# A change to a kernel

A Trainium2 kernel in raw Bass. Each change is traced through the code before it is run; then its result is given, and at the end why.

## The inputs

From the reference program:

~~~python
D_MODEL = 2048
BATCH = 1
SEQ = 512
DEPTH = 1
D_MIX = D_MODEL
W_POOL = D_MIX // 4
W_CONV = D_MIX // 4
W_DSA = D_MIX // 4
W_NSA = D_MIX - W_POOL - W_CONV - W_DSA
HEAD_DIM = 128
POOL_WINDOWS = (2, 4, 8, 16)
N_POOL_GROUPS = len(POOL_WINDOWS)
POOL_GROUP = W_POOL // N_POOL_GROUPS
CONV_WIDTH = 31
DSA_HEADS = W_DSA // HEAD_DIM
IDX_HEADS = 8
IDX_DIM = 64
DSA_TOPK_MAX = 256
NSA_HEADS = W_NSA // HEAD_DIM
NSA_CMP_BLOCK = 32
NSA_CMP_STRIDE = 16
NSA_SEL_BLOCK = 64
NSA_SEL_TOPK = 16
NSA_WINDOW = 512
Q_BLOCK = 128
D_FF = ((8 * D_MODEL + 3 * 256 - 1) // (3 * 256)) * 256
DN_ALPHA = (2 * DEPTH) ** 0.25
DN_BETA = (8 * DEPTH) ** -0.25
ATTN_SCALE = HEAD_DIM ** -0.5
IDX_SCALE = (IDX_HEADS * IDX_DIM) ** -0.5
IN_SIZES = (
    W_POOL,
    W_CONV, W_CONV,
    W_DSA, HEAD_DIM, HEAD_DIM,
    IDX_HEADS * IDX_DIM, IDX_DIM, IDX_HEADS,
    W_NSA,
    HEAD_DIM, HEAD_DIM,
    HEAD_DIM, HEAD_DIM,
    HEAD_DIM, HEAD_DIM,
    NSA_HEADS * 3,
)
def setup_inputs(seed: int = 0) -> dict:
    key = jax.random.key(seed)
    ks = jax.random.split(key, 24)
    L = DEPTH
    def nrm(k, shape, scale):
        return jax.random.normal(k, shape, jnp.float32) * scale
    return {
        'x': nrm(ks[0], (BATCH, SEQ, D_MODEL), 1.0),
        'w_in': nrm(ks[1], (L, D_MODEL, D_IN), D_MODEL ** -0.5),
        'w_out': nrm(ks[2], (L, D_MIX, D_MODEL), D_MIX ** -0.5 * DN_BETA),
        'pool_w': nrm(ks[3], (L, N_POOL_GROUPS, POOL_GROUP, POOL_GROUP), POOL_GROUP ** -0.5),
        'pool_scale': 1.0 + nrm(ks[4], (L, W_POOL), 0.1),
        'conv_w': nrm(ks[5], (L, CONV_WIDTH, W_CONV), CONV_WIDTH ** -0.5),
        'conv_b': nrm(ks[6], (L, W_CONV), 0.02),
        'conv_ln_g': 1.0 + nrm(ks[7], (L, W_CONV), 0.05),
        'conv_ln_b': nrm(ks[8], (L, W_CONV), 0.02),
        'conv_pw_w': nrm(ks[9], (L, W_CONV, W_CONV), W_CONV ** -0.5),
        'conv_pw_b': nrm(ks[10], (L, W_CONV), 0.02),
        'cmp_pos_k': nrm(ks[11], (L, NSA_CMP_BLOCK, HEAD_DIM), 0.1),
        'cmp_pos_v': nrm(ks[12], (L, NSA_CMP_BLOCK, HEAD_DIM), 0.1),
        'cmp_k_w1': nrm(ks[13], (L, NSA_CMP_BLOCK * HEAD_DIM, HEAD_DIM), (NSA_CMP_BLOCK * HEAD_DIM) ** -0.5),
        'cmp_k_w2': nrm(ks[14], (L, HEAD_DIM, HEAD_DIM), HEAD_DIM ** -0.5),
        'cmp_v_w1': nrm(ks[15], (L, NSA_CMP_BLOCK * HEAD_DIM, HEAD_DIM), (NSA_CMP_BLOCK * HEAD_DIM) ** -0.5),
        'cmp_v_w2': nrm(ks[16], (L, HEAD_DIM, HEAD_DIM), HEAD_DIM ** -0.5),
        'ln1_g': 1.0 + nrm(ks[17], (L, D_MODEL), 0.05),
        'ln1_b': nrm(ks[18], (L, D_MODEL), 0.02),
        'ln2_g': 1.0 + nrm(ks[19], (L, D_MODEL), 0.05),
        'ln2_b': nrm(ks[20], (L, D_MODEL), 0.02),
        'w_gate_up': nrm(ks[21], (L, D_MODEL, 2 * D_FF), D_MODEL ** -0.5),
        'w_down': nrm(ks[22], (L, D_FF, D_MODEL), D_FF ** -0.5 * DN_BETA),
    }
def setup_inputs(seed=0):
    import zlib
    import numpy as np
    out = dict(_drawn_inputs(seed))
    spreads = {}
    factors = {'conv_b': 8.0,
     'conv_ln_g': 6.256,
     'conv_ln_b': 24.303,
     'conv_pw_b': 8.0,
     'cmp_pos_k': 8.0,
     'cmp_pos_v': 7.445,
     'cmp_k_w1': 4.116,
     'cmp_k_w2': 4.119,
     'ln1_b': 2.731,
     'ln2_b': 2.875,
     'pool_scale': 3.813}
    for name, (base, spread) in spreads.items():
        noise = np.random.default_rng([zlib.crc32(name.encode()), seed]).standard_normal(out[name].shape)
        drawn = base * np.exp(spread * noise) if base else spread * noise
        out[name] = jnp.asarray(drawn.astype(out[name].dtype))
    for name, factor in factors.items():
        out[name] = (out[name] * factor).astype(out[name].dtype)
    return out
~~~

## The kernel

This version passes the check below. Parts that the changes do not touch are left out, as marked.

~~~python
from contextlib import ExitStack
import numpy as np
import concourse.bass as bass
from concourse import mybir
F32 = mybir.dt.float32
F32R = mybir.dt.float32r
ALU = mybir.AluOpType
ACT = mybir.ActivationFunctionType
AX = mybir.AxisListType
P = 128
SEQ = 512
D_MODEL = 2048
KT = D_MODEL // P
TT = SEQ // P
D_FF = 5632
HEADS = 4
IDX_HEADS, IDX_DIM = 8, 64
TOPK = min(256, SEQ // 4)
CONV_WIDTH = 31
CMP_BLOCK, CMP_STRIDE = 32, 16
N_CMP = (SEQ - CMP_BLOCK) // CMP_STRIDE + 1
# ... lines 22 to 25 left out
SLOPES_DSA = [2.0 ** -(2 * h + 1) for h in range(HEADS)]
SLOPES_NSA = [2.0 ** -(2 * h + 2) for h in range(HEADS)]
MASKED = -1e30
PICKED = -3e38
SLAB = 2048
C_POOL, C_A, C_G, C_DQ, C_IQ, C_IK, C_NQ, C_NG = 0, 512, 1024, 1536, 2304, 2816, 2888, 4168
W_IKW, W_NG = IDX_DIM + IDX_HEADS, 3 * HEADS
N_IDX, N_IKWG, N_CONV, N_POOL, N_QKV = 0, 4, 5, 13, 17
N_IN = 33
# ... lines 35 to 40 left out
CONV_OUT = [S_SPARE, S_CONV, S_CONV + 1, S_CONV + 2]
VEC_ROWS = CONV_WIDTH + 5
V_CB, V_LG, V_LB, V_PB, V_PS = range(CONV_WIDTH, VEC_ROWS)
UNITS = [(S_DQ + h, S_DK, S_DV, SLOPES_DSA[h]) for h in range(HEADS)]
for _h in range(HEADS):
    UNITS += [(S_NQ + _h, S_SK, S_SV, SLOPES_NSA[_h]), (S_NQ + _h, S_WK, S_WV, SLOPES_NSA[_h])]
N_UNITS = len(UNITS)
N_TILES = N_UNITS * TT
# ... lines 49 to 52 left out
TURN_LAG = RING - 1
WEIGH_LAG = TURN_LAG + 2
OUT_LAG = WEIGH_LAG + 1
# ... lines 56 to 58 left out
MIX_ORDER = [0, 1, 4, 5, 6, 7, 2, 3] + list(range(8, 16))
MIX_BANKS = [4, 5, 6, 7, 4, 5, 6, 7]
def head_of(u):
    return u if u < HEADS else HEADS + (u - HEADS) // 2
def closes_head(u):
    return u < HEADS or (u - HEADS) % 2 == 1
def build(nc, x, w_in, w_out, pool_w, pool_scale, conv_w, conv_b, conv_ln_g, conv_ln_b, conv_pw_w,
          conv_pw_b, cmp_pos_k, cmp_pos_v, cmp_k_w1, cmp_k_w2, cmp_v_w1, cmp_v_w2, ln1_g, ln1_b,
          ln2_g, ln2_b, w_gate_up, w_down, out):
    with ExitStack() as ctx:
        def sb(name, shape, dt=F32, where=ctx):
            return where.enter_context(nc.sbuf_tensor(name, shape, dt))
        def sem(name):
            return ctx.enter_context(nc.semaphore(name))
        psum = ctx.enter_context(nc.psum_tensor("psum", [P, 8, SEQ], F32))
        act_hi = sb("act_hi", [P, KT, SEQ], F32R)
        act_lo = sb("act_lo", [P, KT, SEQ], F32R)
        w_hi = sb("w_hi", [P, 2, SLAB], F32R)
        w_lo = sb("w_lo", [P, 2, SLAB], F32R)
        raw = sb("raw", [P, 2, SLAB])
# ... lines 79 to 86 left out
        with mixing:
# ... lines 88 to 97 left out
            iwg = sbm("iwg", [P, TT, W_IKW + W_NG])
# ... lines 99 to 116 left out
        h_hi = sb("h_hi", [P, 4, SEQ], F32R, feed)
        h_lo = sb("h_lo", [P, 4, SEQ], F32R, feed)
# ... lines 119 to 130 left out
        cmp_pT = blk[0:N_CMP, :, :].rearrange("c a b -> c (a b)").rearrange("c (h s) -> c h s", h=HEADS)
        spare_slot = (h_hi[:, :, :].rearrange("p k n -> p (k n)"), h_lo[:, :, :].rearrange("p k n -> p (k n)"))
        late_hi = [act_hi[:, 4 * c:4 * c + 4, :].rearrange("p k n -> p (k n)") for c in range(2)]
        late_lo = [act_lo[:, 4 * c:4 * c + 4, :].rearrange("p k n -> p (k n)") for c in range(2)]
        raw_loaded = [sem(f"raw_loaded{i}") for i in range(2)]
        aux_used = sem("aux_used")
        split_begun = sem("split_begun")
        hi_done = sem("hi_done")
        split_done = sem("split_done")
        slab_done = sem("slab_done")
# ... lines 141 to 183 left out
        cmp_t_ready = sem("cmp_t_ready")
        qk_done = sem("qk_done")
        scored = sem("scored")
        max_ready = sem("max_ready")
        exp_done = sem("exp_done")
        inv_ready = sem("inv_ready")
        prob_ready = sem("prob_ready")
        tr_done = sem("tr_done")
        pt_ready = sem("pt_ready")
# ... lines 193 to 198 stand in the diff
        ln_loaded = sem("ln_loaded")
        tile_done = sem("tile_done")
        tile_added = sem("tile_added")
        var_ready = sem("var_ready")
        std_done = sem("std_done")
        rstd_ready = sem("rstd_ready")
# ... lines 205 to 218 left out
        win = w_in[0].rearrange("(k p) n -> p k n", p=P)
# ... lines 220 to 224 left out
        N_AUX = 6
        FF0 = N_IN + N_OUT
        TILES0 = 8
        def copied(eng, n):
            eng.wait_ge(bank_free[n % 2], n // 2 + 1)
        def tile_ready(eng, group, slab, i):
            if i < TT - 1:
                eng.wait_ge(tile_done, group * (TT - 1) + (i + 1))
            else:
                eng.wait_ge(slab_done, slab + 1)
        def affine_count(i, half):
            return 1 if half == 0 else i + 2
        def aux_slot(a):
            return (N_IN + a) % 2
        block = ctx.enter_context(nc.Block())
        @block.sync
        def _(sp):
            def load(slot, src, shape_k):
                dst = raw[:, slot, 0:shape_k * (SLAB // shape_k)].rearrange("p (k n) -> p k n", k=shape_k)
# ... lines 244 to 252 stand in the diff
            rows = ((conv_w[0], 0, CONV_WIDTH), (conv_b, V_CB, 1), (conv_ln_g, V_LG, 1),
                    (conv_ln_b, V_LB, 1), (conv_pw_b, V_PB, 1), (pool_scale, V_PS, 1))
            for src, at, n in rows:
                nc.sync.dma_start(sel[at:at + n, 0:SEQ], src).then_inc(small_loaded, 16)
            nc.sync.dma_start(sel[0:CMP_BLOCK, SEQ:SEQ + P], cmp_pos_k[0]).then_inc(small_loaded, 16)
            nc.sync.dma_start(sel[CMP_BLOCK:2 * CMP_BLOCK, SEQ:SEQ + P], cmp_pos_v[0]).then_inc(small_loaded, 16)
            nc.sync.dma_start(w2[:, 0, :], cmp_k_w2[0]).then_inc(small_loaded, 16)
            nc.sync.dma_start(w2[:, 1, :], cmp_v_w2[0]).then_inc(small_loaded, 16)
            for n in (2, 3):
                sp.wait_ge(split_done, n - 1)
                load(n % 2, win[:, :, C_IQ + n * P:C_IQ + (n + 1) * P], KT)
            sp.wait_ge(split_done, N_IKWG - 1)
            ikwg = raw[:, 0, 0:KT * (W_IKW + W_NG)].rearrange("p (k n) -> p k n", k=KT)
            nc.sync.dma_start(ikwg[:, :, 0:W_IKW], win[:, :, C_IK:C_IK + W_IKW]).then_inc(raw_loaded[0], 16)
            nc.sync.dma_start(ikwg[:, :, W_IKW:], win[:, :, C_NG:C_NG + W_NG]).then_inc(raw_loaded[0], 16)
            with sp.Fori(0, 4) as c:
                sp.wait_ge(split_done, 2 * c + (N_CONV - 1))
                load(1, win[:, :, bass.ds(c * P + C_G, P)], KT)
                sp.wait_ge(split_done, 2 * c + N_CONV)
                load(0, win[:, :, bass.ds(c * P + C_A, P)], KT)
            def pairs(count, first, column):
                with sp.Fori(0, count) as c:
                    sp.wait_ge(split_done, 2 * c + (first - 1))
                    load(1, win[:, :, bass.ds(c * (2 * P) + column, P)], KT)
                    sp.wait_ge(split_done, 2 * c + first)
                    load(0, win[:, :, bass.ds(c * (2 * P) + (column + P), P)], KT)
# ... lines 279 to 281 left out
            for a in range(N_AUX):
                if a < 2:
                    sp.wait_ge(split_done, N_IN - 1 + a)
                else:
                    sp.wait_ge(aux_used, a - 1)
                slot = (N_IN + a) % 2
                if a < 4:
                    w1 = (cmp_k_w1, cmp_v_w1)[a // 2][0].rearrange("(l d) h -> d l h", d=P)
                    load(slot, w1[:, 16 * (a % 2):16 * (a % 2) + 16, :], 16)
                elif a == 5:
                    load(slot, conv_pw_w[0].rearrange("(k p) n -> p k n", p=P), 4)
                else:
                    nc.sync.dma_start(raw[:, slot, 0:4 * P].rearrange("p (g d) -> p g d", g=4),
                                      pool_w[0].rearrange("g c d -> c g d")).then_inc(raw_loaded[slot], 16)
            for m in range(2):
                sp.wait_ge((pool_done, pw_done)[m], 4)
                load((m + 1) % 2, wout[:, 4 * m:4 * m + 4, 0:SEQ], 4)
            for m in range(2, 4):
                sp.wait_ge(split_done, N_IN + m - 1)
                load((m + 1) % 2, wout[:, 4 * m:4 * m + 4, 0:SEQ], 4)
            sp.wait_ge(mix_split, 16)
# ... lines 303 to 305 left out
            with sp.Fori(1, 4) as n:
                for kq in range(4):
                    sp.wait_ge(split_done, 4 * n + (N_IN + kq - 1))
                    load((kq + 1) % 2, wout[:, 4 * kq:4 * kq + 4, bass.ds(n * SEQ, SEQ)], 4)
            def gate_up(first, chunk):
                for u in range(2):
                    sp.wait_ge(split_done, first + (u - 1))
                    load((u + 1) % 2, wgu[:, :, bass.ds(chunk * P + u * D_FF, P)], KT)
            def down(first, group):
                for n in range(4):
                    sp.wait_ge(split_done, first + (n - 1))
                    load((n + 1) % 2, wdown[:, bass.ds(group * 4, 4), n * SEQ:(n + 1) * SEQ], 4)
            gate_up(FF0, 0)
            sp.wait_ge(split_done, FF0 + 2)
# ... lines 320 to 334 left out
            def store(i, ready, blocks):
                sp.wait_ge(y_ready[i], ready)
                cols = slice(blocks[0] * SEQ, (blocks[-1] + 1) * SEQ)
# ... lines 338 to 344 left out
        def _(pool):
# ... lines 346 to 349 left out
            def split(slot, loads, n, words=SLAB, dst=None, used=-1):
                hi, lo = dst or (w_hi[:, slot, 0:words], w_lo[:, slot, 0:words])
                pool.wait_ge(raw_loaded[slot], loads)
                if used == -1 and not (isinstance(n, int) and n < 2):
                    used = n - 1
                if not (isinstance(used, int) and used <= 0):
                    pool.wait_ge(slab_done, used)
                nc.gpsimd.sem_inc(split_begun, 1)
                nc.gpsimd.tensor_scalar(hi, raw[:, slot, 0:words], 1.0, 1.0, ALU.mult, ALU.mult)\
                    .then_inc(hi_done, 1)
# ... lines 360 to 366 stand in the diff
            nc.gpsimd.affine_select(out=dist[:, :], in_=dist[:, :], compare_op=ALU.is_ge, fill=MASKED,
                                    base=SEQ - P, pattern=[[-1, SEQ]], channel_multiplier=1).then_inc(const_ready, 1)
            nc.gpsimd.iota(cmp_dist[:, :], pattern=[[-P, TT], [CMP_STRIDE, N_CMP]], base=CMP_BLOCK - 1,
                           channel_multiplier=-1, allow_small_or_imprecise_dtypes=True).then_inc(const_ready, 1)
            pool.wait_ge(const_ready, 4)
            nc.gpsimd.affine_select(out=cmp_dist[:, :], in_=cmp_dist[:, :], compare_op=ALU.is_ge, fill=MASKED,
                                    base=-(CMP_BLOCK - 1), pattern=[[P, TT], [-CMP_STRIDE, N_CMP]],
                                    channel_multiplier=1).then_inc(const_ready, 1)
            nc.gpsimd.memset(later[:, :], 0.0).then_inc(const_ready, 1)
            nc.gpsimd.memset(ones[:, :], 1.0 / SEQ).then_inc(const_ready, 1)
            nc.gpsimd.memset(eps[:, :], LN_EPS).then_inc(const_ready, 1)
            nc.gpsimd.iota(inv_count[:, :], pattern=[[1, 16]], base=1, channel_multiplier=0,
                           allow_small_or_imprecise_dtypes=True).then_inc(const_ready, 1)
            pool.wait_ge(const_ready, 6)
# ... lines 381 to 394 stand in the diff
                inv = row_inv[:, g % RING:g % RING + 1]
                pool.wait_ge(inv_ready, g + 1)
                if u < HEADS:
                    ins = nc.gpsimd.tensor_scalar(p, p, inv, 1.0, ALU.mult, ALU.mult)
                else:
                    col = W_IKW + 3 * ((u - HEADS) // 2) + 1 + (u - HEADS) % 2
                    ins = nc.gpsimd.tensor_scalar(p, p, inv, iwg[:, i, col:col + 1], ALU.mult, ALU.mult)
                ins.then_inc(prob_ready, 1)
            def split_piece(m, c):
                slot, cols = (m + 1) % 2, slice(c * SLAB // 4, (c + 1) * SLAB // 4)
                n_piece = 4 * m + c + 1
                if c == 0:
                    pool.wait_ge(raw_loaded[slot], (even, odd)[slot] + 16)
                    pool.wait_ge(slab_done, N_IN)
                nc.gpsimd.tensor_scalar(w_hi[:, slot, cols], raw[:, slot, cols], 1.0, 1.0,
                                        ALU.mult, ALU.mult).then_inc(piece_hi, 1)
                pool.wait_ge(piece_hi, n_piece)
                nc.gpsimd.tensor_tensor(w_lo[:, slot, cols], raw[:, slot, cols],
                                        w_hi[:, slot, cols].bitcast(F32), ALU.subtract).then_inc(piece_lo, 1)
                if c == 3:
                    pool.wait_ge(piece_lo, n_piece)
                    nc.gpsimd.sem_inc(hi_done, 1)
                    nc.gpsimd.sem_inc(split_done, 1)
            pool.wait_ge(gates_ready, 1)
            for g in range(N_TILES):
# ... lines 420 to 423 left out
            def split_pairs(first, end):
                with pool.Fori(first, end) as c:
                    split(1, c * 16 + (odd + 16), 2 * c + N_IN)
                    split(0, c * 16 + (even + 16), 2 * c + (N_IN + 1))
            def apply_gain(i, half):
                pool.wait_ge(xn_ready, affine_count(i, half))
                nc.gpsimd.tensor_tensor(acc[:, i, :], acc[:, i, :], ln_g[:, :], ALU.mult).then_inc(gained_pool, 1)
            def add_bias(i, done):
# ... lines 432 to 435 left out
                for h in range(2):
                    cols = slice(h * D_MODEL // 2, (h + 1) * D_MODEL // 2)
# ... lines 438 to 441 left out
            split(1, odd + 16 * ff_pair, FF0 - 2)
            split(0, even + 16 * ff_pair, FF0 - 1, dst=spare_slot, used=0)
            split(0, even + 16 * (ff_pair + 1), FF0, used=FF0 - 2)
            split(1, odd + 16 * (ff_pair + 1), FF0 + 1, used=FF0)
# ... lines 446 to 448 left out
            n_late = N_IN + 2 * (pairs - 1)
            for c, loads in ((0, odd + 16 * pairs), (1, even + 16 * pairs)):
                split(1 - c, loads, n_late + c, dst=(late_hi[c], late_lo[c]), used=n_late - 2)
# ... lines 452 to 455 left out
        def _(pe):
            def passes(out_ap, stat_hi, stat_lo, mov_hi, mov_lo, first, last):
                nc.tensor.matmul(out_ap, stat_hi, mov_hi, start=first, stop=False)
                nc.tensor.matmul(out_ap, stat_hi, mov_lo, start=False, stop=False)
                return nc.tensor.matmul(out_ap, stat_lo, mov_hi, start=False, stop=last)
            pe.wait_ge(ident_ready, 1)
            def turn_x(i):
                pe.wait_ge(x_loaded[i], 16)
                for q in range(4):
# ... lines 465 to 467 left out
                    for k in range(4):
                        mm = nc.tensor.transpose(psum[:, 2 + g % 6, k * P:(k + 1) * P],
                                                 x_nat[:, i, (4 * q + k) * P:(4 * q + k + 1) * P], ident[:, :])
                    mm.then_inc(xt_done, 1)
            def feature_slab(bank, slot, ready, m=P):
                pe.wait_ge(split_done, ready)
                for k in range(KT):
                    cols = slice(k * m, (k + 1) * m)
                    mm = passes(psum[0:m, bank, :], w_hi[:, slot, cols], w_lo[:, slot, cols],
                                act_hi[:, k, :], act_lo[:, k, :], k == 0, k == KT - 1)
                return mm
            def proj_slab(n, m=P, free=None):
# ... lines 480 to 482 left out
                feature_slab(parity, parity, n + 1, m).then_inc(slab_done, 1)
            def proj_pairs(first, count):
                with pe.Fori(0, count) as c:
                    for b in (1, 0):
                        pe.wait_ge(bank_free[b], c + ((first - 1) // 2 + (1 - b)))
                        feature_slab(b, b, 2 * c + (first + 2 - b)).then_inc(slab_done, 1)
            half_toks = SEQ // 2
            turn_x(0)
# ... lines 491 to 499 stand in the diff
                    if half == 0 and k in (KT // 2 - 1, 3 * KT // 4 - 1):
                        turn_x(2 if k < KT // 2 else 3)
            mm.then_inc(slab_done, 1)
            proj_slab(1)
            proj_slab(2, free=1)
            proj_slab(3, free=1)
            proj_slab(N_IKWG, m=W_IKW + W_NG, free=2)
# ... lines 507 to 512 left out
            proj_pairs(N_CONV, 2)
            width = W_IKW + W_NG
            copied(pe, N_IKWG)
            for i in range(TT):
                mm = nc.tensor.transpose(psum[:, 6, i * width:(i + 1) * width],
                                         proj[0:width, S_IKWG, i * P:(i + 1) * P], ident[0:width, 0:width])
            mm.then_inc(iwg_t, 1)
            pe.wait_ge(ik_dup, 16)
            for e in range(3 * IDX_HEADS):
# ... lines 522 to 524 left out
                half = slice(64 * (h % 2), 64 * (h % 2) + 64)
                keys = proj[0:64, S_IKWG, 0:(i + 1) * P] if h % 2 == 0 else ik_high[:, 0:(i + 1) * P]
                nc.tensor.matmul(psum[:, 2 + e % 4, 0:(i + 1) * P], proj[half, S_IQ + h // 2, i * P:(i + 1) * P],
                                 keys, start=True, stop=True).then_inc(logit_done, 1)
            proj_pairs(N_CONV + 4, 11)
            pe.wait_ge(channel_sum, 1)
            nc.tensor.matmul(psum[:, 2, :], ones[:, :], tmp_a, start=True, stop=True).then_inc(mean_done, 1)
            proj_pairs(N_CONV + 26, 1)
            pe.wait_ge(channel_sum, 2)
            nc.tensor.matmul(psum[:, 3, :], ones[:, :], squares[:, 0, :], start=True, stop=True).then_inc(var_done, 1)
            for v, slot in enumerate((S_DV, S_SV, S_WV)):
                copied(pe, SLAB_OF[slot])
                for j in range(TT):
                    mm = nc.tensor.transpose(psum[:, 4 + v, j * P:(j + 1) * P], proj[:, slot, j * P:(j + 1) * P],
                                             ident[:, :])
# ... lines 540 to 546 stand in the diff
            for a in range(4):
                slot, kv = aux_wait(a), a // 2
                pe.wait_ge(blk_ready, 2 * kv + 2)
                for l in range(16):
                    row = 16 * (a % 2) + l
                    mm = nc.tensor.matmul(psum[:, kv, 0:N_CMP], raw[:, slot, l * P:(l + 1) * P],
                                          blk[:, kv, row * CMP_BLOCK:row * CMP_BLOCK + N_CMP],
                                          start=row == 0, stop=row == CMP_BLOCK - 1)
                mm.then_inc(aux_used, 1)
            def mix_product(m):
                bank, chunk = MIX_BANKS[m], MIX_ORDER[m]
                if m >= 4:
                    pe.wait_ge(mix_split, m - 3)
                if chunk < 4:
                    pe.wait_ge(pool_in, chunk + 1)
                    nc.tensor.matmul(psum[:, bank, :], raw[:, pool_slot, chunk * P:(chunk + 1) * P],
                                     proj[:, S_POOL + chunk, :], start=True, stop=True).then_inc(pool_done, 1)
                    return
                for c in range(4):
                    at = c * SEQ + (chunk - 4) * P
                    mm = nc.tensor.matmul(psum[:, bank, :], raw[:, pw_slot, at:at + P], proj[:, CONV_OUT[c], :],
                                          start=c == 0, stop=c == 3)
                mm.then_inc(pw_done, 1)
            def scores(g):
                q, k, _, _ = UNITS[g // TT]
                i = g % TT
                if g >= 2:
                    pe.wait_ge(scored, g - 1)
# ... lines 575 to 598 left out
            for e in range(HEADS * TT):
                h, i = e // TT, e % TT
                mm = nc.tensor.matmul(psum[:, 0, e * N_CMP:(e + 1) * N_CMP],
                                      proj[:, S_NQ + h, i * P:(i + 1) * P], cmp_kT[:, :], start=True, stop=True)
            mm.then_inc(cmp_logit, 1)
# ... lines 604 to 606 left out
            def turn(g):
                i = g % TT
                pe.wait_ge(prob_ready, g + 1)
                if g < 2:
                    pe.wait_ge(mix_split, 6)
                else:
                    pe.wait_ge(pt_ready, g - 1)
                for j in range(i + 1):
                    mm = nc.tensor.transpose(psum[:, 4 + g % 2, j * P:(j + 1) * P],
                                             proj[:, T_SLOTS[g % RING], j * P:(j + 1) * P], ident[:, :])
                mm.then_inc(tr_done, 1)
            def weigh(u):
                v = UNITS[u][2]
                o = head_of(u)
                opens = u < HEADS or (u - HEADS) % 2 == 0
                pe.wait_ge(pt_ready, TT * (u + 1))
                if opens:
                    pe.wait_ge(mix_split, max(7 + o, 8))
                for j in range(TT):
                    mm = nc.tensor.matmul(psum[:, 6 + o % 2, j * P:SEQ], proj[:, v, j * P:(j + 1) * P],
                                          pt[:, u % 2, 4 * j * P:4 * j * P + (TT - j) * P],
                                          start=opens and j == 0, stop=u < HEADS and j == TT - 1)
                if u >= HEADS and closes_head(u):
                    pe.wait_ge(cmp_t_ready, HEADS)
# ... lines 631 to 637 stand in the diff
                    turn(g - TURN_LAG)
                if g >= WEIGH_LAG and (g - WEIGH_LAG) % TT == TT - 1:
                    weigh((g - WEIGH_LAG) // TT)
                if g == HEADS * TT:
                    pe.wait_ge(cmp_prob, 1)
                    for h in range(HEADS):
                        if h >= 2:
                            pe.wait_ge(cmp_t_ready, h - 1)
                        for i in range(TT):
                            e = h * TT + i
                            mm = nc.tensor.matmul(psum[0:N_CMP, h % 2, i * P:(i + 1) * P],
# ... lines 649 to 679 stand in the diff
                    e = 4 * i + q
                    if e >= 6:
                        pe.wait_ge(x1_lo, e - 5)
                    elif e >= 4:
                        pe.wait_ge(tile_added, TILES0 + 12 + (e - 2) + 1)
                    for k in range(4):
# ... lines 686 to 709 stand in the diff
                    pe.wait_ge(hid_ready, free)
                for u in range(2):
                    feature_slab(4 + 2 * (j % 2) + u, (u + 1) % 2, first + (u + 1)).then_inc(slab_done, 1)
# ... lines 713 to 720 stand in the diff
                toks = slice(half * half_toks, (half + 1) * half_toks)
                for v in range(2):
                    u = 1 - v if half == 0 else v
                    pe.wait_ge(split_done, FF0 + 1 + v)
                    for k in range(KT):
                        cols = slice(k * P, (k + 1) * P)
                        mm = passes(psum[:, 4 + u, toks], w_hi[:, 1 - u, cols], w_lo[:, 1 - u, cols],
                                    act_hi[:, k, toks], act_lo[:, k, toks], k == 0, k == KT - 1)
                        if half == 0 and v == 1 and k in (KT // 2 - 1, 3 * KT // 4 - 1):
                            turn_x1(2 if k < KT // 2 else 3)
                    if half == 1:
                        mm.then_inc(slab_done, 1)
# ... lines 733 to 742 left out
            first = 12 * last + FF0 + 8
            added = 16 * last + TILES0 + 16
            def token_tile(bank, i, w_h, w_l, ks):
                toks = slice(i * P, (i + 1) * P)
                for k in ks:
                    cols = slice(k * SEQ, (k + 1) * SEQ)
                    out_ap = psum[:, bank, :]
                    nc.tensor.matmul(out_ap, h_hi[:, k, toks], w_h[:, cols], start=k == 0, stop=False)
                    nc.tensor.matmul(out_ap, h_lo[:, k, toks], w_h[:, cols], start=False, stop=False)
                    mm = nc.tensor.matmul(out_ap, h_hi[:, k, toks], w_l[:, cols], start=False, stop=k == 3)
                return mm
            for n in range(2):
                slot = (n + 1) % 2
                pe.wait_ge(split_done, first + n + 1)
                for ks in ((0, 1, 2), (3,)):
                    pe.wait_ge(hid_lo, 4 * last + ks[-1] + 1)
                    for i in range(TT):
                        if ks[0] == 0:
                            pe.wait_ge(tile_added, added + 4 * n - 4 + i + 1)
                        mm = token_tile(i, i, w_hi[:, slot, :], w_lo[:, slot, :], ks)
                        if ks[0] == 3:
                            mm.then_inc(tile_done if i < TT - 1 else slab_done, 1)
            for i in range(TT):
                for n in (2, 3):
                    pe.wait_ge(split_done, first + n + 1)
                    if n == 2:
                        pe.wait_ge(tile_added, added + 4 + i + 1)
                    token_tile(4 * (n - 2) + i, i, late_hi[n - 2], late_lo[n - 2], range(4))\
                        .then_inc(tile_done if i < TT - 1 else slab_done, 1)
        @block.scalar
        def _(act):
            for i in range(TT):
                for q in range(4):
                    g = 4 * i + q
                    act.wait_ge(xt_done, g + 1)
                    nc.scalar.copy(act_hi[:, 4 * q:4 * q + 4, i * P:(i + 1) * P],
                                   psum[:, 2 + g % 6, :].rearrange("p (k s) -> p k s", k=4)).then_inc(xt_hi, 1)
            def copy_out(n, slot, scale=1.0, rows=P):
                act.wait_ge(slab_done, n + 1)
                nc.scalar.activation(proj[0:rows, slot, :], psum[0:rows, n % 2, :], ACT.Copy,
                                     scale=scale).then_inc(bank_free[n % 2], 1)
            def conv_gate(c):
                n = N_CONV + 2 * c
                act.wait_ge(slab_done, n + 1)
# ... lines 787 to 790 left out
            copy_out(N_IKWG, S_IKWG, rows=W_IKW + W_NG)
            copied(act, N_IKWG)
# ... lines 793 to 796 left out
            nc.scalar.activation(iwg[:, :, W_IKW:], iwg[:, :, W_IKW:], ACT.Sigmoid).then_inc(gates_ready, 1)
# ... lines 798 to 808 left out
            for s in range(14):
# ... lines 810 to 812 left out
                elif 6 <= s < 10:
# ... lines 814 to 828 left out
            for v, slot in enumerate((S_DV, S_SV, S_WV)):
# ... lines 830 to 835 left out
            def mix_high(m):
                chunk, product = MIX_ORDER[m], psum[:, MIX_BANKS[m], :]
                if chunk < 4:
                    act.wait_ge(pool_done, chunk + 1)
                    nc.scalar.activation(act_hi[:, chunk, :], product, ACT.Copy,
                                         scale=vecs[:, chunk, V_PS:V_PS + 1]).then_inc(mix_hi, 1)
                else:
                    act.wait_ge(pw_done, chunk - 3)
                    nc.scalar.activation(act_hi[:, chunk, :], product, ACT.Identity,
# ... lines 845 to 866 left out
            for h in range(HEADS):
                cols = slice(h * TT * N_CMP, (h + 1) * TT * N_CMP)
                nc.scalar.activation(cmp_p[:, cols], cmp_p[:, cols], ACT.Exp, scale=SLOPES_NSA[h])\
                    .then_inc(cmp_exp, 1)
            def turned(g):
# ... lines 872 to 875 left out
                dst = pt[:, u % 2, :].rearrange("p (b s) -> p b s", s=P)[:, i:i + 3 * i + 1:3, :]
                nc.scalar.copy(dst, psum[:, 4 + g % 2, 0:(i + 1) * P].rearrange("p (b s) -> p b s", s=P))\
                    .then_inc(pt_ready, 1)
            def head_out(u):
                if closes_head(u):
                    o = head_of(u)
                    act.wait_ge(pv_done, u + 1)
                    nc.scalar.copy(act_hi[:, MIX_ORDER[8 + o], :], psum[:, 6 + o % 2, :]).then_inc(mix_hi, 1)
            for g in range(TURN_LAG, N_TILES + OUT_LAG):
                if TURN_LAG <= g < N_TILES + TURN_LAG:
                    turned(g - TURN_LAG)
                if RING <= g < N_TILES:
# ... lines 888 to 890 left out
            def deviation(i, half):
                act.wait_ge(var_ready, TT * half + i + 1)
                nc.scalar.activation(std[:, i:i + 1], moments[:, i, 1:2], ACT.Sqrt, bias=eps[:, :])\
                    .then_inc(std_done, 1)
            def normal(i, half):
                act.wait_ge(rstd_ready, TT * half + i + 1)
                nc.scalar.activation(acc[:, i, :], acc[:, i, :], ACT.Identity, bias=shift[:, i:i + 1],
                                     scale=rstd[:, i:i + 1]).then_inc(xn_ready, 1)
            def x1_high(i):
                for q in range(4):
                    e = 4 * i + q
                    act.wait_ge(x1_t, e + 1)
                    nc.scalar.copy(act_hi[:, 4 * q:4 * q + 4, i * P:(i + 1) * P],
# ... lines 904 to 915 left out
            def gate(j, q, slab):
                act.wait_ge(slab_done, slab + 1)
# ... lines 918 to 920 left out
            def hidden_hi(j, q):
                act.wait_ge(hid_ready, q + 1)
                nc.scalar.copy(h_hi[:, j % 4, :], hid[:, j % 2, :]).then_inc(hid_hi, 1)
# ... lines 924 to 927 left out
            with act.Fori(0, FF_GROUPS - 1) as g:
# ... lines 929 to 932 left out
                act.wait_ge(slab_done, g * 12 + (FF0 + 14))
# ... lines 934 to 945 left out
        def _(ve):
# ... lines 947 to 951 left out
            for i in range(TT):
                for q in range(4):
                    g = 4 * i + q
                    here = (slice(None), slice(4 * q, 4 * q + 4), slice(i * P, (i + 1) * P))
                    ve.wait_ge(xt_hi, g + 1)
                    nc.vector.tensor_tensor(act_lo[here], psum[:, 2 + g % 6, :].rearrange("p (k s) -> p k s", k=4),
                                            act_hi[here].bitcast(F32), ALU.subtract).then_inc(xt_lo, 1)
# ... lines 959 to 965 left out
            def conv_value(c):
                n = N_CONV + 2 * c + 1
                copied(ve, n - 1)
                ve.wait_ge(slab_done, n + 1)
                nc.vector.tensor_tensor(proj[:, S_CONV + c, :], psum[:, n % 2, :], proj[:, S_CONV + c, :],
                                        ALU.mult).then_inc(bank_free[n % 2], 1)
# ... lines 972 to 974 left out
            nc.vector.tensor_copy(iwg[:, :, :].rearrange("p i w -> p (i w)"), psum[:, 6, 0:TT * (W_IKW + W_NG)])\
                .then_inc(iwg_ready, 1)
            ve.wait_ge(iwg_ready, 1)
            nc.vector.tensor_scalar(iwg[:, :, IDX_DIM:W_IKW], iwg[:, :, IDX_DIM:W_IKW], IDX_SCALE, None, ALU.mult)\
                .then_inc(iwg_ready, 1)
            ve.wait_ge(iwg_ready, 2)
            for e in range(3 * IDX_HEADS):
# ... lines 982 to 986 left out
                if h > 0:
                    ve.wait_ge(relu_used, e)
                    nc.vector.scalar_tensor_tensor(out=score, in0=relu_ring[:, e % 6, 0:w], scalar=weight,
                                                   in1=score, op0=ALU.mult, op1=ALU.add).then_inc(relu_used, 1)
                else:
                    nc.vector.tensor_scalar(score, relu_ring[:, e % 6, 0:w], weight, None, ALU.mult)\
# ... lines 993 to 996 left out
            for i in range(1, TT):
# ... lines 998 to 1005 left out
                link(nc.vector.tensor_scalar(score, score, 0.5 * PICKED, MASKED, ALU.is_gt, ALU.mult))
# ... lines 1007 to 1023 left out
            for g in range(4):
# ... lines 1025 to 1029 left out
                for s in range(g + 1):
                    step, dst = 2 ** s, bufs[s % 2]
# ... lines 1032 to 1034 left out
                win = 2 ** (g + 1)
# ... lines 1036 to 1047 left out
            for c in range(4):
                y = proj[:, CONV_OUT[c], :]
                nc.vector.tensor_tensor(y, y, psum[:, 2, :], ALU.subtract).then_inc(centred, 1)
# ... lines 1051 to 1058 left out
            for kv, slot in enumerate((S_CK, S_CV)):
                copied(ve, SLAB_OF[slot])
                src = proj[:, slot, :].rearrange("p (c b) -> p b c", b=CMP_STRIDE)
                dst = blk[:, kv, :].rearrange("p (l c) -> p l c", c=CMP_BLOCK)
# ... lines 1063 to 1072 left out
            for c in range(4):
                y = proj[:, CONV_OUT[c], :]
                nc.vector.tensor_tensor(y, y, rstd_conv, ALU.mult).then_inc(normed, 1)
            def mix_lo(m, bank, **affine):
                lo, hi = act_lo[:, MIX_ORDER[m], :], act_hi[:, MIX_ORDER[m], :].bitcast(F32)
# ... lines 1078 to 1083 left out
                ins.then_inc(mix_split, 1)
# ... lines 1085 to 1090 left out
            def add_distance(g):
# ... lines 1092 to 1100 left out
                nc.vector.tensor_tensor_reduce(out=proj[:, T_SLOTS[g % RING], 0:w], in0=psum[:, 2 + g % 2, 0:w], in1=d,
                                               scale=1.0, scalar=PICKED, op0=ALU.add, op1=ALU.max,
                                               accum_out=row_max[:, g % RING:g % RING + 1]).then_inc(scored, 1)
                ve.wait_ge(scored, g + 1)
                nc.vector.tensor_scalar(neg_max[:, g % RING:g % RING + 1], row_max[:, g % RING:g % RING + 1], 0.1 * MASKED,
                                        -UNITS[u][3], ALU.max, ALU.mult).then_inc(max_ready, 1)
# ... lines 1107 to 1141 left out
            def compressed_probs():
                ve.wait_ge(cmp_exp, HEADS)
# ... lines 1144 to 1149 left out
                nc.vector.tensor_tensor(rows, rows, cmp_r[:, :].unsqueeze(2).to_broadcast([P, 16, N_CMP]),
                                        ALU.mult).then_inc(cmp_prob, 1)
            ve.wait_ge(gates_ready, 1)
            for g in range(RING, N_TILES + LO_LAG):
# ... lines 1154 to 1163 left out
                if g == HEADS * TT:
                    for h in range(HEADS):
                        ve.wait_ge(cmp_t, h + 1)
                        nc.vector.tensor_copy(cmp_pT[:, h, :], psum[0:N_CMP, h % 2, :]).then_inc(cmp_t_ready, 1)
            def add_out(n, i):
                cols = acc[:, i, n * SEQ:(n + 1) * SEQ]
                tile_ready(ve, n, N_IN + 4 * n + 3, i)
                nc.vector.scalar_tensor_tensor(out=cols, in0=cols, scalar=ALPHA, in1=psum[:, 4 * (n % 2) + i, :],
                                               op0=ALU.mult, op1=ALU.add).then_inc(tile_added, 1)
                ve.wait_ge(tile_added, TILES0 + 4 * n + i + 1)
                link(nc.vector.bn_stats(stats[:, i, n, :], cols))
            def add_down(group, slab, n, i, with_stats=False):
                cols = acc[:, i, n * SEQ:(n + 1) * SEQ]
                tile_ready(ve, group * 4 + (4 + n), slab + n, i)
                nc.vector.tensor_tensor(cols, cols, psum[:, i, :], ALU.add).then_inc(tile_added, 1)
                if with_stats:
                    ve.wait_ge(tile_added, group * 16 + (TILES0 + 16 + 4 * n + i + 1))
# ... lines 1181 to 1184 left out
            def rstd_of(i, half):
                ve.wait_ge(std_done, TT * half + i + 1)
# ... lines 1187 to 1190 left out
            def gain(i, half):
                ve.wait_ge(xn_ready, affine_count(i, half))
                nc.vector.tensor_tensor(acc[:, i, :], acc[:, i, :], ln_g[:, :], ALU.mult).then_inc(gained, 1)
# ... lines 1194 to 1201 left out
            def scale_and_shift(i, cols, count, done):
                ve.wait_ge(rstd_ready, count)
                y = acc[:, i, cols]
                nc.vector.scalar_tensor_tensor(out=y, in0=y, scalar=rstd[:, i:i + 1], in1=ln_b[:, cols],
                                               op0=ALU.mult, op1=ALU.add).then_inc(done[i], 1)
            def x1_split(i):
                for q in range(4):
# ... lines 1209 to 1211 left out
                    nc.vector.tensor_tensor(act_lo[here],
                                            psum[:, X1_BANKS[e % 6], :].rearrange("p (k s) -> p k s", k=4),
                                            act_hi[here].bitcast(F32), ALU.subtract).then_inc(x1_lo, 1)
# ... lines 1215 to 1238 left out
            def hidden(j, q, slab):
                ve.wait_ge(slab_done, slab + 1)
# ... lines 1241 to 1243 left out
                nc.vector.tensor_tensor(hid[:, j % 2, :], psum[:, 5 + 2 * (j % 2), :], silu_g[:, j % 2, :],
                                        ALU.mult).then_inc(hid_ready, 1)
            def hidden_lo(j, q):
                ve.wait_ge(hid_hi, q + 1)
                nc.vector.tensor_tensor(h_lo[:, j % 4, :], hid[:, j % 2, :], h_hi[:, j % 4, :].bitcast(F32),
                                        ALU.subtract).then_inc(hid_lo, 1)
# ... lines 1250 to 1269 left out
            slab = 12 * last + FF0 + 8
# ... lines 1271 to 1275 left out
            added = 16 * last + TILES0 + 16 + 8
            def add_late(i, n):
                if i < TT - 1:
                    ve.wait_ge(tile_done, finished + 2 * i + (n - 2) + 1)
                else:
                    ve.wait_ge(slab_done, slab + n + 1)
                cols = acc[:, i, n * SEQ:(n + 1) * SEQ]
                nc.vector.tensor_tensor(cols, cols, psum[:, 4 * (n - 2) + i, :], ALU.add).then_inc(tile_added, 1)
                ve.wait_ge(tile_added, added + 2 * i + (n - 2) + 1)
# ... lines 1285 to 1316 left out
~~~

## The check

Each version is built for the chip and then run in the instruction-level simulator with its race detector on. The run must end, and the outputs must be finite and agree with the reference within bounds. A version can fail by a data race, a semaphore race, a deadlock, NaN or inf, wrong values, a read of memory that it has not written, or a refusal by the build. The simulator fills memory that was never written with NaN and refuses most reads of bytes that still belong to an earlier tile. The race detector takes semaphore waits and drains, with what follows from them, as order. Queue order serves between TensorE's matmuls and transposes, except in the row-tile case below; on another engine it does not order a compute instruction's write after an earlier compute instruction's read, whatever the distance. It also counts as data races, when nothing orders them, two engines on one PSUM bank and 32-partition quadrant, reads included; two matmuls from different row tiles of one tiling mode into one bank and quadrant; and two Pool instructions in which different Q7 cores both read or both write the same 16 partitions, the cores being counted from each operand's start partition. A wait on an engine's compute instruction covers its earlier compute instructions. Most reads of SBUF or PSUM bytes last written under another tensor's name are refused, padding included.

## Change 1, to the kernel above

~~~diff
--- before.py
+++ after.py
@@ -193,6 +193,9 @@
         pv_done = sem("pv_done")
         mix_hi = sem("mix_hi")
         mix_split = sem("mix_split")
+        half_loaded = [sem(f"half_loaded{i}") for i in range(2)]
+        half_hi = sem("half_hi")
+        half_lo = sem("half_lo")
         piece_hi = sem("piece_hi")
         piece_lo = sem("piece_lo")
         resid_loaded = sem("resid_loaded")
@@ -244,9 +247,12 @@
                 nc.sync.dma_start(dst, src).then_inc(raw_loaded[slot], 16)
             def x_tile(i):
                 nc.sync.dma_start(x_nat[:, i, :], x_dram[:, i, :]).then_inc(x_loaded[i], 16)
-            load(0, win[:, :, C_IQ:C_IQ + P], KT)
             x_tile(0)
             x_tile(1)
+            for h in range(2):
+                dst = raw[:, 0, h * (SLAB // 2):(h + 1) * (SLAB // 2)].rearrange("p (k n) -> p k n", n=P)
+                nc.sync.dma_start(dst, win[:, h * (KT // 2):(h + 1) * (KT // 2), C_IQ:C_IQ + P])\
+                    .then_inc(half_loaded[h], 16)
             x_tile(2)
             x_tile(3)
             load(1, win[:, :, C_IQ + P:C_IQ + 2 * P], KT)
@@ -360,7 +366,17 @@
                 pool.wait_ge(hi_done, n + 1)
                 nc.gpsimd.tensor_tensor(lo, raw[:, slot, 0:words], hi.bitcast(F32), ALU.subtract)\
                     .then_inc(split_done, 1)
-            split(0, 16, 0)
+            for h in range(2):
+                cols = slice(h * (SLAB // 2), (h + 1) * (SLAB // 2))
+                pool.wait_ge(half_loaded[h], 16)
+                nc.gpsimd.tensor_scalar(w_hi[:, 0, cols], raw[:, 0, cols], 1.0, 1.0, ALU.mult, ALU.mult)\
+                    .then_inc(half_hi, 1)
+                pool.wait_ge(half_hi, h + 1)
+                nc.gpsimd.tensor_tensor(w_lo[:, 0, cols], raw[:, 0, cols], w_hi[:, 0, cols].bitcast(F32),
+                                        ALU.subtract).then_inc(half_lo, 1)
+            pool.wait_ge(half_lo, 2)
+            nc.gpsimd.sem_inc(hi_done, 1)
+            nc.gpsimd.sem_inc(split_done, 1)
             nc.gpsimd.iota(dist[:, :], pattern=[[1, SEQ]], base=-(SEQ - P), channel_multiplier=-1,
                            allow_small_or_imprecise_dtypes=True).then_inc(const_ready, 1)
             pool.wait_ge(const_ready, 2)
@@ -381,14 +397,14 @@
             nc.gpsimd.affine_select(out=later[:, :], in_=later[:, :], compare_op=ALU.is_ge, fill=MASKED,
                                     base=0, pattern=[[-1, P]], channel_multiplier=1).then_inc(const_ready, 1)
             split(1, 16, 1)
-            split(0, 32, 2)
+            split(0, 16, 2)
             split(1, 32, 3)
-            split(0, 64, N_IKWG, KT * (W_IKW + W_NG))
+            split(0, 48, N_IKWG, KT * (W_IKW + W_NG))
             with pool.Fori(0, (N_IN - N_CONV) // 2) as c:
                 split(1, c * 16 + 48, 2 * c + N_CONV)
-                split(0, c * 16 + 80, 2 * c + (N_CONV + 1))
+                split(0, c * 16 + 64, 2 * c + (N_CONV + 1))
             odd = 16 * (N_IN // 2 + N_AUX // 2)
-            even = 16 * (N_IN // 2 + 2 + N_AUX // 2)
+            even = 16 * (N_IN // 2 + 1 + N_AUX // 2)
             def normalise(g):
                 u, i = g // TT, g % TT
                 p = proj[:, T_SLOTS[g % RING], 0:(i + 1) * P]
@@ -491,9 +507,10 @@
             turn_x(1)
             for half in range(2):
                 pe.wait_ge(xt_lo, 8 * half + 8)
-                pe.wait_ge(split_done, 1)
                 toks = slice(half * half_toks, (half + 1) * half_toks)
                 for k in range(KT):
+                    if half == 0 and k % (KT // 2) == 0:
+                        pe.wait_ge(half_lo, k // (KT // 2) + 1)
                     cols = slice(k * P, (k + 1) * P)
                     mm = passes(psum[:, 0, toks], w_hi[:, 0, cols], w_lo[:, 0, cols],
                                 act_hi[:, k, toks], act_lo[:, k, toks], k == 0, k == KT - 1)
@@ -540,7 +557,7 @@
                 mm.then_inc(v_t, 1)
             def aux_wait(a):
                 slot = aux_slot(a)
-                pe.wait_ge(raw_loaded[slot], 16 * (N_IN // 2 + (2 if slot == 0 else 0) + a // 2 + 1))
+                pe.wait_ge(raw_loaded[slot], 16 * (N_IN // 2 + (1 if slot == 0 else 0) + a // 2 + 1))
                 return slot
             copied(pe, N_IN - 1)
             copied(pe, N_IN - 2)
@@ -631,7 +648,29 @@
                     mm = nc.tensor.matmul(psum[:, 6 + o % 2, :], cmp_v[:, :], cmp_pT[:, o - HEADS, :],
                                           start=False, stop=True)
                 mm.then_inc(pv_done, 1)
+            def ring(slab):
+                return w_hi[:, slab % 2, :], w_lo[:, slab % 2, :]
+            def out_tile(n, part, i, slab):
+                toks, out_ap = slice(i * P, (i + 1) * P), psum[:, 4 * (n % 2) + i, :]
+                w_h, w_l = slab
+                for k in range(4):
+                    t, cols = 4 * part + k, slice(k * SEQ, (k + 1) * SEQ)
+                    first_mm, last_mm = t == 0, t == KT - 1
+                    nc.tensor.matmul(out_ap, act_hi[:, t, toks], w_h[:, cols], start=first_mm, stop=False)
+                    nc.tensor.matmul(out_ap, act_lo[:, t, toks], w_h[:, cols], start=False, stop=False)
+                    mm = nc.tensor.matmul(out_ap, act_hi[:, t, toks], w_l[:, cols], start=False, stop=last_mm)
+                return mm
             for g in range(TURN_LAG, N_TILES + WEIGH_LAG):
+                i = g - (N_TILES + WEIGH_LAG - TT)
+                if i >= 0:
+                    if i == 0:
+                        nc.tensor.sem_inc(tile_added, TILES0)
+                        pe.wait_ge(cmp_t_ready, HEADS)
+                        pe.wait_ge(scored, N_TILES)
+                        pe.wait_ge(split_done, N_IN + 1)
+                    mm = out_tile(0, 0, i, ring(N_IN))
+                    if i == TT - 1:
+                        mm.then_inc(slab_done, 1)
                 if RING <= g < N_TILES:
                     scores(g)
                 if TURN_LAG <= g < N_TILES + TURN_LAG:
@@ -649,31 +688,28 @@
                                                   cmp_p[:, e * N_CMP:(e + 1) * N_CMP], ident[:, :],
                                                   start=True, stop=True)
                         mm.then_inc(cmp_t, 1)
-            pe.wait_ge(mix_split, 16)
-            nc.tensor.sem_inc(tile_added, TILES0)
-            def token_slabs(bank0, slots, first, hi, lo, tiles, added, stops=True):
-                for s, slot in enumerate(slots):
-                    pe.wait_ge(split_done, first + (s + 1))
+            for n in range(3):
+                for part in range(1 if n == 0 else 0, 4):
+                    slab = N_IN + 4 * n + part
+                    pe.wait_ge(split_done, slab + 1)
+                    if n == 0:
+                        pe.wait_ge(mix_split, (8, 8, 12, 16)[part])
                     for i in range(TT):
-                        if s == 0:
-                            pe.wait_ge(tile_added, added + (i + 1))
-                        for k in range(4):
-                            t = tiles * s + k
-                            toks, cols = slice(i * P, (i + 1) * P), slice(k * SEQ, (k + 1) * SEQ)
-                            out_ap = psum[:, bank0 + i, :]
-                            first_mm = s == 0 and k == 0
-                            last_mm = stops and s == len(slots) - 1 and k == 3
-                            nc.tensor.matmul(out_ap, hi[:, t, toks], w_hi[:, slot, cols], start=first_mm, stop=False)
-                            nc.tensor.matmul(out_ap, lo[:, t, toks], w_hi[:, slot, cols], start=False, stop=False)
-                            mm = nc.tensor.matmul(out_ap, hi[:, t, toks], w_lo[:, slot, cols],
-                                                  start=False, stop=last_mm)
+                        if part == 0 and n >= 2:
+                            pe.wait_ge(tile_added, TILES0 + 4 * (n - 2) + i + 1)
+                        mm = out_tile(n, part, i, ring(slab))
                         if i == TT - 1:
                             mm.then_inc(slab_done, 1)
-                        elif stops and s == len(slots) - 1:
+                        elif part == 3:
                             mm.then_inc(tile_done, 1)
-            for n in range(3):
-                token_slabs(4 * (n % 2), (1, 0, 1, 0), N_IN + 4 * n, act_hi, act_lo, 4, 4 * n)
-            token_slabs(4, (1, 0), N_IN + 12, act_hi, act_lo, 4, 12, stops=False)
+            for part in range(2):
+                slab = N_IN + 12 + part
+                pe.wait_ge(split_done, slab + 1)
+                for i in range(TT):
+                    if part == 0:
+                        pe.wait_ge(tile_added, TILES0 + 4 + i + 1)
+                    mm = out_tile(3, part, i, ring(slab))
+                mm.then_inc(slab_done, 1)
             def turn_x1(i):
                 pe.wait_ge(x1_ready[i], 1)
                 for q in range(4):
@@ -686,24 +722,17 @@
                         mm = nc.tensor.transpose(psum[:, X1_BANKS[e % 6], k * P:(k + 1) * P],
                                                  acc[:, i, (4 * q + k) * P:(4 * q + k + 1) * P], ident[:, :])
                     mm.then_inc(x1_t, 1)
-            last_slabs = ((8, w_hi[:, 1, :], w_lo[:, 1, :]), (12,) + spare_slot)
             pe.wait_ge(split_done, FF0 - 1)
             for i in range(TT):
                 if i == TT - 1:
                     turn_x1(0)
-                for s, (t, w_h, w_l) in enumerate(last_slabs):
-                    if s == 1:
+                for part, slab in ((2, ring(FF0 - 2)), (3, spare_slot)):
+                    if part == 3:
                         pe.wait_ge(split_done, FF0)
-                    for k in range(4):
-                        toks, cols = slice(i * P, (i + 1) * P), slice(k * SEQ, (k + 1) * SEQ)
-                        out_ap = psum[:, 4 + i, :]
-                        nc.tensor.matmul(out_ap, act_hi[:, t + k, toks], w_h[:, cols], start=False, stop=False)
-                        nc.tensor.matmul(out_ap, act_lo[:, t + k, toks], w_h[:, cols], start=False, stop=False)
-                        mm = nc.tensor.matmul(out_ap, act_hi[:, t + k, toks], w_l[:, cols],
-                                              start=False, stop=s == 1 and k == 3)
+                    mm = out_tile(3, part, i, slab)
                     if i == TT - 1:
                         mm.then_inc(slab_done, 1)
-                    elif s == 1:
+                    elif part == 3:
                         mm.then_inc(tile_done, 1)
             def hidden(j, first, free=None):
                 if free is not None:
@@ -713,8 +742,18 @@
             def down(first, group):
                 pe.wait_ge(hid_lo, group * 4 + 4)
                 for n in range(4):
-                    token_slabs(0, ((n + 1) % 2,), first + n, h_hi, h_lo, 0,
-                                group * 16 + (4 * n + TILES0 + 4 * 4 - 4))
+                    slot = (n + 1) % 2
+                    pe.wait_ge(split_done, first + (n + 1))
+                    for i in range(TT):
+                        pe.wait_ge(tile_added, group * 16 + (4 * n + TILES0 + 4 * 4 - 4 + i + 1))
+                        for k in range(4):
+                            toks, cols = slice(i * P, (i + 1) * P), slice(k * SEQ, (k + 1) * SEQ)
+                            out_ap = psum[:, i, :]
+                            nc.tensor.matmul(out_ap, h_hi[:, k, toks], w_hi[:, slot, cols], start=k == 0, stop=False)
+                            nc.tensor.matmul(out_ap, h_lo[:, k, toks], w_hi[:, slot, cols], start=False, stop=False)
+                            mm = nc.tensor.matmul(out_ap, h_hi[:, k, toks], w_lo[:, slot, cols],
+                                                  start=False, stop=k == 3)
+                        mm.then_inc(tile_done if i < TT - 1 else slab_done, 1)
             turn_x1(1)
             for half in range(2):
                 pe.wait_ge(x1_lo, 8 * half + 8)
~~~

### Trace

1. The diff, in its order.
   - Three new names: `half_loaded[0..1]`, `half_hi`, `half_lo`.
   - Sync: slab 0 arrives as two half DMAs into `raw[:, 0, ...]`, after `x_tile(0)` and `x_tile(1)`, counted on `half_loaded`.
   - Pool: `split(0, 16, 0)` becomes two half splits plus `sem_inc` on `hi_done` and `split_done`.
   - Pool constants: slot 0 counts fall by 16 (16, 48, `c * 16 + 64`, `even`).
   - PE slab 0: waits on `half_lo` at k = 0 and 8.
   - `aux_wait`: slot 0 offset 2 becomes 1.
   - New `ring` and `out_tile`; part 0 of n = 0 moves into the attention loop, banks 0 to 3.
   - `token_slabs` goes; output loops, last slabs and `down` are rewritten.

2. Half loads. Half h covers columns 1024h to 1024h+1023 of `raw` slot 0, viewed as [128, 8, 128]; the source is `win[:, 8h:8h+8, ...]`, the same shape. Each half has its own semaphore, incremented by one DMA, so 16 means that half has landed. Together they fill the 2048 words.

3. The half split. For h = 0, Pool waits `half_loaded[0]` 16, writes `w_hi`, waits `half_hi` 1 and writes `w_lo`; h = 1 repeats with 2. Could `half_lo` 1 be met by the wrong increment? The second `w_lo` instruction follows the wait on `half_hi` 2, whose producer comes after the first `w_lo` on Pool, and a wait covers earlier instructions. So the increments are ordered. `pool.wait_ge(half_lo, 2)` stands before both `sem_inc` calls, so `split_done` 1 still means that `raw` slot 0 has been read. The sync load for n = 2 waits for exactly that.

4. `split_begun` loses one increment, as the halves do not raise it. Does any wait count it? No printed line waits on it; Pool itself waits on `hi_done`, and the existing `split_piece` also raises `hi_done` and `split_done` but not `split_begun`. The omitted lines cannot be decided. `hi_done` is 1 after the halves, and `split(1, 16, 1)` waits for 2 after its own increment, so that count agrees.

5. Slot 0 counts. `raw_loaded[0]` now receives 16 for n = 2, 32 more from the two `ikwg` DMAs (48), then 14 loads. The Fori waits for 64 at c = 0, 160 at c = 6 and 272 at c = 13; 272 is 16 * 17. `even` is 16 * (17 + 3), and `aux_wait(1)` asks 16 * (16 + 1 + 0 + 1) = 288, the eighteenth load. All agree. Slot 1 is untouched: `aux_wait(0)` asks 16 * 17 as before.

6. PE slab 0. At half 0, k = 0 waits `half_lo` 1 and reads columns 0 to 1023 through k = 7; k = 8 waits 2. Half 1 follows both. Each `w_lo` half followed a wait on its `w_hi` half, so both operands are covered. The later overwrite of slot 0 by n = 2 waits `slab_done` 1. The x transposes of tiles 0 and 1 depend on x loads and copies, not on slab 0, and the half loads and half splits wait for nothing from PE, so the new load order makes no cycle.

7. The early tile's position. N_TILES is 48 and WEIGH_LAG is RING + 1, so i = 0 falls at g = 45 + RING and i = 3 at g = 48 + RING, the last trip. RING's value is left out. Can PE wait for scores it has not issued? For RING of at least 3 all `scores` calls precede g = 48. Turns through tile 45 have been issued by then, so with RING at least 3 tile 47's ring slot belongs to an already turned tile. Nothing in `scored` 48 needs PE to go further.

8. Banks 0 and 1 at that point. They last held the compressed transposes, read by Vector into `cmp_pT`, each copy raising `cmp_t_ready`. `pe.wait_ge(cmp_t_ready, HEADS)` covers all four. The earlier logits in bank 0 precede `cmp_prob`, for which PE waited. Banks 2 and 3 hold scores; their printed reader is the `tensor_tensor_reduce` raising `scored`, one per tile, and `scored` 48 covers both. The following steps read SBUF. No bank conflict appears here.

9. Operands of the early tile. Part 0 reads chunks 0 to 3, which are mix indices 0, 1, 6 and 7. Is there a wait for `mix_split` 8? The inserted block has none, but `weigh(0)` earlier on PE ran `pe.wait_ge(mix_split, max(7 + o, 8))`. ACT meanwhile writes chunks 8 and above, which are disjoint. The weights are slab 33, slot 1; `split_done` 34 follows all four pieces. Those pieces wait for `slab_done` 33 and their load, all earlier, so Pool needs nothing later from PE.

10. Accumulation. Each tile opens its own bank with `start` at t = 0 and stays open while PE writes banks 4 to 7 in `turn` and `weigh`. The PSUM page of the Trainium skill says `start`-type clearing reaches only the bank written, so the partial sums survive. Parts 1 to 3 add with `start=False`.

11. The removed `mix_split` 16 wait. Part 1 reads chunks 4 to 7 (indices 2 to 5) under 8; part 2 reads 8 to 11 under 12; part 3 reads 12 to 15 under 16. n = 1 opens banks 4 to 7 after that 16, so the head copies and `mix_lo` reads are finished, and the last `weigh` waited on `pt_ready` 48. Its old waits of 5 to 8 were met by the credit of 8 anyway. n = 2 asks 9 to 12 and n = 3 asks 13 to 16, as before.

12. `slab_done` 34 now comes before `weigh(11)`. Does someone take it for the end of attention? Pool uses it to refill slot 1 of `w_hi`, whose readers are those tiles. The `spare_slot` split follows a wait on `slab_done` 46, and sync waits `mix_split` 16 itself. `tile_added`'s credit precedes every printed Vector increment, which follow `tile_done` or `slab_done`.

13. Rewritten loops. `ring(45)`, `ring(46)` and `ring(47)` give slots 1, 0, 1. Last parts 2 and 3 give t = 8 and 12, with stop at t = 15. `down` keeps slot, waits and increments, its `tile_added` sum being the old `added + (i + 1)`.

14. Weighing: the riskiest new access is the write to banks 0 to 3 during attention, closed by `pe.wait_ge(cmp_t_ready, HEADS)` and `pe.wait_ge(scored, N_TILES)`. What remains open is an unseen wait on `split_begun` and the value of RING. The expected result is a pass.

Verdict before the run: it passes the check (chance of passing: 84 in 100).

### Result

The version passed the check.

## Why change 1 passed

A near version failed with a semaphore race:

~~~text
SemaphoreRace: Pool (I-418) waits for semaphore $100 raw_loaded0 >= 16, which can be met by SP (I-54) (incremented it to 16) and also by SP (I-55) (incremented it to 32): on hardware the wait may pass after either.
~~~

From that version to this one:

~~~diff
--- before.py
+++ after.py
@@ -194,4 +194,5 @@
         mix_hi = sem("mix_hi")
         mix_split = sem("mix_split")
+        half_loaded = [sem(f"half_loaded{i}") for i in range(2)]
         half_hi = sem("half_hi")
         half_lo = sem("half_lo")
@@ -252,5 +253,5 @@
                 dst = raw[:, 0, h * (SLAB // 2):(h + 1) * (SLAB // 2)].rearrange("p (k n) -> p k n", n=P)
                 nc.sync.dma_start(dst, win[:, h * (KT // 2):(h + 1) * (KT // 2), C_IQ:C_IQ + P])\
-                    .then_inc(raw_loaded[0], 16)
+                    .then_inc(half_loaded[h], 16)
             x_tile(2)
             x_tile(3)
@@ -368,5 +369,5 @@
             for h in range(2):
                 cols = slice(h * (SLAB // 2), (h + 1) * (SLAB // 2))
-                pool.wait_ge(raw_loaded[0], 16 * (h + 1))
+                pool.wait_ge(half_loaded[h], 16)
                 nc.gpsimd.tensor_scalar(w_hi[:, 0, cols], raw[:, 0, cols], 1.0, 1.0, ALU.mult, ALU.mult)\
                     .then_inc(half_hi, 1)
@@ -397,12 +398,12 @@
                                     base=0, pattern=[[-1, P]], channel_multiplier=1).then_inc(const_ready, 1)
             split(1, 16, 1)
-            split(0, 48, 2)
+            split(0, 16, 2)
             split(1, 32, 3)
-            split(0, 80, N_IKWG, KT * (W_IKW + W_NG))
+            split(0, 48, N_IKWG, KT * (W_IKW + W_NG))
             with pool.Fori(0, (N_IN - N_CONV) // 2) as c:
                 split(1, c * 16 + 48, 2 * c + N_CONV)
-                split(0, c * 16 + 96, 2 * c + (N_CONV + 1))
+                split(0, c * 16 + 64, 2 * c + (N_CONV + 1))
             odd = 16 * (N_IN // 2 + N_AUX // 2)
-            even = 16 * (N_IN // 2 + 3 + N_AUX // 2)
+            even = 16 * (N_IN // 2 + 1 + N_AUX // 2)
             def normalise(g):
                 u, i = g // TT, g % TT
@@ -557,5 +558,5 @@
             def aux_wait(a):
                 slot = aux_slot(a)
-                pe.wait_ge(raw_loaded[slot], 16 * (N_IN // 2 + (3 if slot == 0 else 0) + a // 2 + 1))
+                pe.wait_ge(raw_loaded[slot], 16 * (N_IN // 2 + (1 if slot == 0 else 0) + a // 2 + 1))
                 return slot
             copied(pe, N_IN - 1)
~~~

The weakest place is the first slab, which now arrives by two DMAs while Pool begins on the first half before the second need have landed. The line that keeps it right is `.then_inc(half_loaded[h], 16)`, paired with `pool.wait_ge(half_loaded[h], 16)`: one DMA raises each semaphore, so 16 can only mean that this half is complete.

The near version put both halves on `raw_loaded[0]` and waited for `16 * (h + 1)`. No wait stands between the two `dma_start` calls, so both can be in flight. The message says that the wait `raw_loaded0 >= 16` can be met by I-54 or by I-55, both on SP; by the counts 16 and 32 these are the two half loads, the first DMAs that raise it. The rule is in the message and in the DMA page of the Trainium skill: two DMAs in flight on one semaphore can fill each other's count, and partial increments do not tell whose bytes landed. On trn2 that page records stale reads from this sharing, so the near version's fault is a chip hazard too; the near version on a chip is not run.

On the PE side, `half_lo` is raised by Pool after each `w_lo` half, and PE waits for 1 at k = 0 and 2 at k = 8.

The trace in hindsight. The forecast was right. Step 2 decided it: "Each half has its own semaphore, incremented by one DMA", which is exactly what the near version lacked; step 3 closed the Pool increments that follow. Recounted, 272 and 288 for slot 0, 45 + RING and 48 + RING for the early tiles, and the waits 9 to 12 and 13 to 16 all hold.

Step 4 left the unseen readers of `split_begun` open and step 7 assumed RING of at least 3; the pass settles both for the simulator. Steps 8 and 12 spoke only of printed readers and increments, so they too rested partly on left-out lines.

To carry over. When one DMA is cut into parts that are consumed as they land, check that each part still in flight has its own semaphore; a rising count on a shared one does not show which part has arrived.
